# A change to a kernel

A Trainium2 kernel in raw Bass for eight cores. Each change is traced through the code before it is run; then its result is given, and at the end why.

## The inputs

From the reference program:

~~~python
D_MODEL = 1024
BATCH = 8
SEQ = 2048
DEPTH = 1
CHUNK = 64
Q_BLOCK = 128
N_MEM = 256
N_DIFF_HEADS = 4
DIFF_V_DIM = D_MODEL // 2 // N_DIFF_HEADS
DIFF_QK_DIM = DIFF_V_DIM // 2
N_FOX_HEADS = 4
FOX_HEAD_DIM = D_MODEL // 2 // N_FOX_HEADS
N_CROSS_HEADS = 4
CROSS_HEAD_DIM = D_MODEL // N_CROSS_HEADS
N_BUCKETS = 32
MAX_DISTANCE = 128
N_GROUPS = 4
EXPERTS_PER_GROUP = 4
N_EXPERTS = N_GROUPS * EXPERTS_PER_GROUP
TOP_K_IN_GROUP = 2
D_EXPERT = D_MODEL // 2
FORGET_BIAS_INIT = 2.0
EPS = 1e-6
NEG_INF = -1e30
DIFF_WIDTH = N_DIFF_HEADS * DIFF_V_DIM
FOX_WIDTH = N_FOX_HEADS * FOX_HEAD_DIM
MIX_WIDTH = DIFF_WIDTH + FOX_WIDTH
COL_SIZES = [
    N_DIFF_HEADS * 2 * DIFF_QK_DIM,
    N_DIFF_HEADS * 2 * DIFF_QK_DIM,
    DIFF_WIDTH,
    FOX_WIDTH,
    FOX_WIDTH,
    FOX_WIDTH,
    N_FOX_HEADS,
]
IN_COLS = sum(COL_SIZES)
SPLITS = [int(v) for v in np.cumsum(COL_SIZES)[:-1]]
def setup_inputs(seed: int = 0) -> dict:
    key = jax.random.key(seed)
    ks = iter(jax.random.split(key, 48))
    L, D = DEPTH, D_MODEL
    def nrm(shape, scale):
        return scale * jax.random.normal(next(ks), shape, jnp.float32)
    def gain(shape):
        return 1.0 + nrm(shape, 0.02)
    return {
        "x": nrm((BATCH, SEQ, D), 1.0),
        "mem": nrm((BATCH, N_MEM, D), 1.0),
        "rel_bias": nrm((N_BUCKETS, N_DIFF_HEADS), 0.5),
        "norm_mix_g": gain((L, D)),
        "w_in": nrm((L, D, IN_COLS), D ** -0.5),
        "b_forget": FORGET_BIAS_INIT + nrm((L, N_FOX_HEADS), 0.1),
        "diff_q_norm_g": gain((L, DIFF_QK_DIM)),
        "diff_k_norm_g": gain((L, DIFF_QK_DIM)),
        "diff_lambda_q1": nrm((L, DIFF_QK_DIM), 0.1),
        "diff_lambda_k1": nrm((L, DIFF_QK_DIM), 0.1),
        "diff_lambda_q2": nrm((L, DIFF_QK_DIM), 0.1),
        "diff_lambda_k2": nrm((L, DIFF_QK_DIM), 0.1),
        "diff_subln_g": gain((L, DIFF_V_DIM)),
        "fox_q_norm_g": gain((L, FOX_HEAD_DIM)),
        "fox_k_norm_g": gain((L, FOX_HEAD_DIM)),
        "fox_out_norm_g": gain((L, FOX_HEAD_DIM)),
        "w_out": nrm((L, MIX_WIDTH, D), MIX_WIDTH ** -0.5),
        "norm_cross_g": gain((L, D)),
        "norm_mem_g": gain((L, D)),
        "w_cq": nrm((L, D, D), D ** -0.5),
        "w_ckv": nrm((L, D, 2 * D), D ** -0.5),
        "cross_q_norm_g": gain((L, CROSS_HEAD_DIM)),
        "cross_k_norm_g": gain((L, CROSS_HEAD_DIM)),
        "w_co": nrm((L, D, D), D ** -0.5),
        "norm_ffn_g": gain((L, D)),
        "w_group_router": nrm((L, D, N_GROUPS), D ** -0.5),
        "b_group_router": nrm((L, N_GROUPS), 0.01),
        "w_expert_router": nrm((L, D, N_EXPERTS), D ** -0.5),
        "b_expert_router": nrm((L, N_EXPERTS), 0.01),
        "w_exp_gate": nrm((L, N_EXPERTS, D, D_EXPERT), D ** -0.5),
        "w_exp_up": nrm((L, N_EXPERTS, D, D_EXPERT), D ** -0.5),
        "w_exp_down": nrm((L, N_EXPERTS, D_EXPERT, D), D_EXPERT ** -0.5),
    }
~~~

## The kernel

This version passes the check below. Parts that the changes do not touch are left out, as marked.

~~~python
import math
from contextlib import ExitStack
import numpy as np
import concourse.bass as bass
import concourse.mybir as mybir
from concourse.bass_utils import run_bass_kernel_spmd
F32 = mybir.dt.float32
BF16 = mybir.dt.bfloat16
AF = mybir.ActivationFunctionType
ALU = mybir.AluOpType
AX = mybir.AxisListType
S = 2048
D = 1024
NT = 16
NEG = -30000.0
EPS = 1e-6
LAM_INIT = 0.8 - 0.6 * math.exp(0.0)
class Signal:
    def __init__(self, nc, name, counted):
        self.sem = nc.alloc_semaphore(name)
        self.name = name
        self.count = 0
        self.table = {}
        self.counted = counted
    def at(self, *event, by=1):
        self.count += by
        self.table[event] = self.count
        return self.sem
    def no(self, *event):
        if self.counted is None:
            return 0
        return self.counted[self.name][event]
    def all(self):
        if self.counted is None:
            return 0
        return max(self.counted[self.name].values())
class Stream:
    def __init__(self, engine):
        self.e = engine
        self.passed = {}
    def wait_ge(self, signal, value):
        if value > self.passed.get(signal.name, 0):
            self.passed[signal.name] = value
            self.e.wait_ge(signal.sem, value)
def _t5_bucket_np(rel):
    nb = 16
    max_exact = 8
    ret = (rel > 0).astype(np.int32) * nb
    n = np.abs(rel)
    nf = np.maximum(n, 1).astype(np.float32)
    large = max_exact + (np.log(nf / np.float32(max_exact)) / np.float32(math.log(128 / max_exact))
                         * np.float32(nb - max_exact)).astype(np.int32)
    large = np.minimum(large, nb - 1)
    return ret + np.where(n < max_exact, n, large)
B_ID, B_BLK, B_ONE, B_STRI, B_IOTA, B_MF, B_MD = (128 * i for i in range(7))
F_TRI, F_ONE = 0, 128
P_PP, P_LAM, P_BF, P_RT, P_C15, P_GAIN, P_RB = 0, 10, 266, 270, 290, 294, 550
P_W = 554
NSLOT, PER = 4, 12
NTILE = NSLOT * PER
R_IOTA, R_STRI, R_TOK, R_PRI, R_THR, R_LT, R_P = 0, 128, 256, 288, 292, 308, 564
R_W = 566
def _make_consts():
    p = np.arange(128)[:, None]
    f = np.arange(128)[None, :]
    ones = np.ones((128, 128), dtype=np.float32)
    half = np.concatenate([(p == f), ((p // 64) == (f // 64)), ones, (p < f), f * ones, np.where(p <= f, 0.0, NEG),
                           np.where((p >= 64) & (f < 64), NEG, 0.0)], axis=1).astype(np.float32)
    full = np.concatenate([(p <= f), ones], axis=1).astype(np.float32)
    line = np.zeros((32, 384), dtype=np.float32)
    line[_t5_bucket_np((127 - np.arange(384)).astype(np.int32)), np.arange(384)] = 1.0
    return half, full, line
def _make_route_consts():
    c = np.zeros((128, R_W), dtype=np.float32)
    p = np.arange(128)[:, None]
    c[:, R_IOTA:R_IOTA + 128] = np.arange(128)
    c[:, R_STRI:R_STRI + 128] = p < np.arange(128)
    c[:, R_TOK:R_TOK + 32] = np.arange(32) % 16
    c[:, R_PRI:R_PRI + 4] = 4 - np.arange(4)
    c[:, R_THR:R_THR + 16] = 128 * np.arange(16)
    c[:, R_LT:R_LT + 256] = (np.arange(16)[None, :] < np.arange(16)[:, None]).reshape(1, 256)
    c[:, R_P:R_P + 1] = p
    c[:, R_P + 1:R_P + 2] = p + 1
    return c
def moe_tiles():
    return [(slot * PER + pos, slot) for pos in range(PER) for slot in range(NSLOT) if slot * PER + pos < NTILE - 1]
def head_cols(H):
    if H < 4:
        return (H * 128, 512 + H * 128, 1024 + H * 128)
    h = H - 4
    return (1536 + h * 128, 2048 + h * 128, 2560 + h * 128)
PAIRS = [(4, 5), (6, 7), (0, 0), (1, 1), (2, 2), (3, 3)]
FOX = 2
STEPS = [(I, j) for I in range(4) for j in range(4 * I + 4)]
# ... lines 95 to 104 left out
    def head(f):
        return [("A", f, tg) for tg in range(4)]
    def memory(k):
        return [("mA", 2 * k), ("mA", 2 * k + 1)]
    def values(k):
        return [("mV", k, 0), ("mV", k, 1)]
    chunks = sum([head(f) for f in range(12)], []) + memory(0) + head(12) + head(13) + memory(1) + head(14) + values(0) + head(15) + values(1)
    after = {2: [("gate", 1)], 4: [("biasT",)], 8: [("split",)], 12: [("turnk", 0)], 14: [("turnk", 1)], 16: [("turnq", 0)], 18: [("turnq", 1)]}
    last = None
    for n, st in enumerate(chunks):
# ... lines 115 to 117 left out
        last = st if st[0] != "mV" else None
        walk += after.get(n, [])
    return walk
def attention_walk():
    steps = [(p, n) for p in range(6) for n in range(len(STEPS))]
    walk = []
    later = []
    ended = []
    last = None
    for k in range(len(steps) + 2):
        if k < len(steps):
            walk.append(("S",) + steps[k])
        if k >= 2:
            p, n = steps[k - 2]
            I, j = STEPS[n]
            if j == 0 and ended and ended[0] != last:
                walk.append(("T",) + ended.pop(0))
            walk.append(("AV", p, n))
            if j == 4 * I + 3:
                last = (p, I)
                walk.append(("O", p, I))
                later.append([4, "R", p, I])
                if I == 3:
# ... lines 141 to 151 left out
CONVERTS = [8, 30]
# ... lines 153 to 172 left out
def cross_walk():
    units = [(tg, h) for tg in range(4) for h in range(4)]
    walk = []
    for u in range(17):
        if u < 16:
            walk.append(("S",) + units[u])
        if u >= 1:
            walk.append(("AV",) + units[u - 1])
    return walk
def numbered(walk, kinds):
    return {st: k for k, st in enumerate([st for st in walk if st[0] in kinds])}
def build_program(counted=None):
    nc = bass.Bass("TRN2", target_bir_lowering=False)
    def din(name, shape):
        return nc.dram_tensor(name, list(shape), F32, kind="ExternalInput").ap()
# ... lines 188 to 204 left out
    out_d = nc.dram_tensor("out", [S, D], F32, kind="ExternalOutput").ap()
    wgu_d = nc.dram_tensor("wgu", [16 * 128, 8192], BF16, kind="Internal").ap()
    wdn_d = nc.dram_tensor("wdn", [16 * 128, 4096], BF16, kind="Internal").ap()
    y_d = nc.dram_tensor("yrows", [(NTILE - 1) * 128, D], F32, kind="Internal").ap()
    bt_d = nc.dram_tensor("btline", [128 * 1536], F32, kind="Internal").ap()
    h_d = nc.dram_tensor("hrows", [S, D], BF16, kind="Internal").ap()
    es = ExitStack()
    def sb(name, shape, dt=F32):
        return es.enter_context(nc.sbuf_tensor(name, list(shape), dt))
# ... lines 214 to 233 left out
    bta = sb("bt", [128, 2048], BF16)
# ... lines 235 to 241 left out
    ident, blk, ones = half[:, B_ID:B_ID + 128], half[:, B_BLK:B_BLK + 128], half[:, B_ONE:B_ONE + 128]
# ... lines 243 to 249 left out
    ET = [eta[:, 1024 * i:1024 * (i + 1)] for i in range(4)]
    wring = [wrall[:, 4096 * i:4096 * (i + 1)] for i in range(3)]
    wslot = [wrall[:, 1024 * i:1024 * (i + 1)] for i in range(12)]
    wcq = [wring[1][:, 0:2048], wring[1][:, 2048:4096], aux[:, 0:2048], aux[:, 2048:4096]]
    hT = mixT
    qT = big[:, 0:16384].rearrange("p (h s) -> p h s", s=S)
    kT = big[:, 16384:32768].rearrange("p (h s) -> p h s", s=S)
    vaug = big[:, 32768:49408].rearrange("p (t h w) -> p t h w", h=8, w=130)
    kaug, qaug = aux[:, 0:2048], aux[:, 2048:4096]
    oF = aux[:, 4096:6144].bitcast(F32)
    BTh, BTl = (bta[:, 1024 * i:1024 * (i + 1)].rearrange("p (h q) -> p h q", q=256) for i in range(2))
    memT = aux[:, 4096:6144].rearrange("p (c n) -> p c n", n=256)
    augk = aux[:, 6144:8192].rearrange("p (t n) -> p t n", n=128)
    augq = eta[:, 0:2048].rearrange("p (t n) -> p t n", n=128)
    wv = [big[:, 16384 + 4096 * i:16384 + 4096 * (i + 1)] for i in range(2)]
    xst = [big[:, 24576 + 2048 * i:24576 + 2048 * (i + 1)].bitcast(F32) for i in range(4)]
    BTf = big[:, 6144:8192].bitcast(F32).rearrange("p (h q) -> p h q", q=256)
    btl = big[:, 8192:8192 + 3072].bitcast(F32).rearrange("p (h v) -> p h v", v=384)
    rbB = rsa[0:32, 0:512].rearrange("p (h n) -> p h n", n=128)
    gB = bta[:].bitcast(F32)
# ... lines 270 to 274 left out
    psall = nc.alloc_psum_tensor("ps", [128, 4096], F32)
# ... lines 276 to 279 left out
    def pair(b):
        return psall[:, 512 * b:512 * (b + 2)].rearrange("p (c q) -> p c q", q=512)
    accAB = psall[:, 2048:3072].rearrange("p (c q) -> p c q", q=512)[:, :, 0:390].rearrange("p c (t w) -> p c t w", w=130)
    accC = ps[6][:, 0:260].rearrange("p (c w) -> p c w", w=130)
    def acc(c, t):
        return ps[4 + c][:, 130 * t:130 * t + 129] if t < 3 else ps[6][:, 130 * c:130 * c + 129]
# ... lines 286 to 292 left out
    NY = len(yb)
    xrow = [aux[:, 1024 * i:1024 * (i + 1)] for i in range(4)]
    hrow = ET + [vflat[:, 0:1024], vflat[:, 1024:2048]]
    NH = len(hrow)
# ... lines 297 to 305 left out
    RT = rsb[0]
    RU = rsb[1]
# ... lines 308 to 311 left out
    def signal(name):
        s = Signal(nc, name, counted)
        signals.append(s)
        return s
# ... lines 316 to 340 left out
    bias_done = signal("bias_done")
# ... lines 342 to 349 left out
    exp_done = signal("exp_done")
# ... lines 351 to 358 left out
    res_added = signal("res_added")
    cq_mm = signal("cq_mm")
    cq_sq = signal("cq_sq")
    cq_ss = signal("cq_ss")
    cq_rstd = signal("cq_rstd")
    cq_out = signal("cq_out")
    cs_mm = signal("cs_mm")
    cs_exp = signal("cs_exp")
    cv_mm = signal("cv_mm")
    cv_recip = signal("cv_recip")
    cv_out = signal("cv_out")
    route_mm = signal("route_mm")
    route_v = signal("route_v")
    route_a = signal("route_a")
    rank_mm = signal("rank_mm")
    table_mm = signal("table_mm")
    rows_zeroed = signal("rows_zeroed")
    rows_turned = signal("rows_turned")
    xT_done = signal("xT_done")
# ... lines 378 to 408 left out
    s_use = numbered(walk, ("S",))
# ... lines 410 to 415 left out
    def cq_bank(u):
        return 2 + 2 * (u % 2) if u < NT - 6 else 2 * ((u - (NT - 6)) % 3)
    cwalk = cross_walk()
    c_use = numbered(cwalk, ("S",))
    c_back = {k: st[1:] for st, k in c_use.items()}
    norms = [(0, t) for t in range(NT)] + [(1, t) for t in range(2)] + [(2, t) for t in range(NT)] + [(3, t) for t in range(NT)]
    norm_no = {st: n for n, st in enumerate(norms)}
    norm_dst = [hT, memT, hT2, hT2]
    def norm_row(stage, t):
        return xrow[t % 4] if stage == 3 else xn[norm_no[stage, t] % 2]
    def norm_src(stage, t):
        return xst[norm_no[stage, t] % 4] if stage < 2 else xres[:, t, :]
    def heads(p):
        return PAIRS[p] if p < FOX else PAIRS[p][:1]
    out_third = [2, 0]
    tiles = moe_tiles()
    n_sent = len(tiles)
    def bc4(ap2):
        return ap2.unsqueeze(2).broadcast_to([128, NT, 4])
    pri = rcst[:, R_PRI:R_PRI + 4].unsqueeze(1).broadcast_to([128, NT, 4])
    mg, eg, sel, m1 = (RT[:, 64 * i:64 * (i + 1)].rearrange("p (t g) -> p t g", g=4) for i in range(4))
    m2 = RT[:, 256:320].rearrange("p (t g) -> p t g", g=4)
# ... lines 438 to 443 left out
    def sp_program(sp):
        e = sp.e
        def load_rows(stage, t):
            n = norm_no[stage, t]
            if n >= 4:
                sp.wait_ge(row_scaled, row_scaled.no(*norms[n - 4]))
            src = x_d if stage == 0 else mem_d
            e.dma_start(out=xst[n % 4], in_=src[t * 128:(t + 1) * 128, :]).then_inc(got_x[n % 4].at(stage, t, by=16), 16)
        def load_gain(stage):
            e.dma_start(out=gains[stage], in_=norm_gain[stage].partition_broadcast(128)).then_inc(got_gain[stage].at(by=16), 16)
# ... lines 454 to 456 left out
        for t in range(2, 10):
            load_rows(0, t)
        sp.wait_ge(line_done, line_done.all())
        e.dma_start(out=bt_d.rearrange("(p r) -> p r", r=1536), in_=btl.rearrange("p h v -> p (h v)")).then_inc(line_stored.at(by=16), 16)
        for t in range(10, NT):
            load_rows(0, t)
        sp.wait_ge(line_stored, line_stored.all())
        for h in range(4):
            e.dma_start(out=BTf[:, h, :],
                        in_=bt_d[127:127 + 128 * 1535].rearrange("(p r) -> p r", r=1535)[:, 384 * h:384 * h + 256]).then_inc(got_bias.at(h, by=16), 16)
        load_gain(1)
        load_rows(1, 0)
        load_rows(1, 1)
        e.dma_start(out=rcst[:], in_=rcst_d[:, :]).then_inc(got_rcst.at(by=16), 16)
        sp.wait_ge(aug_turned, aug_turned.all())
        sp.wait_ge(proj_mm, proj_mm.all())
        load_gain(2)
        for p in range(6):
            sp.wait_ge(score_mm, score_mm.no(p, len(STEPS) - 1))
            if p == 5:
                load_gain(3)
            for H in heads(p):
                for t in (H, H + 8):
                    e.dma_start(out=xres[:, t, :], in_=x_d[t * 128:(t + 1) * 128, :]).then_inc(got_xres[t].at(by=16), 16)
        for t in range(NT):
            sp.wait_ge(row_scaled, row_scaled.no(3, t))
            e.dma_start(out=h_d[t * 128:(t + 1) * 128, :], in_=xrow[t % 4]).then_inc(row_stored[t % 4].at(t, by=16), 16)
        for i, (a, slot) in enumerate(tiles):
            sp.wait_ge(y_lower, y_lower.no(i))
            sp.wait_ge(y_upper, y_upper.no(i))
            e.dma_start(out=y_d[a * 128:(a + 1) * 128, :], in_=yb[i % NY]).then_inc(sent[i % NY].at(i, by=16), 16)
        sp.wait_ge(out_stored, out_stored.all())
    def pool_program(po):
        e = po.e
        def load_f(f):
            if f >= 12:
                po.wait_ge(proj_mm, proj_mm.no("A", f - 12, 3))
            e.dma_start(out=wslot[f % 12], in_=wqk_d[f]).then_inc(got_f[f % 12].at(f, by=16), 16)
        def load_third(k, src, what):
            e.dma_start(out=wring[k], in_=src).then_inc(got_third[k].at(*what, by=16), 16)
        def convert(n):
            ex, k = divmod(n, 3)
            dst = wgu_d[ex * 128:(ex + 1) * 128, k * 4096:(k + 1) * 4096] if k < 2 else wdn_d[ex * 128:(ex + 1) * 128, :]
            e.dma_start(out=dst, in_=w_exp_d[ex][:, k * 4096:(k + 1) * 4096]).then_inc(converted.at(n, by=16), 16)
        e.dma_start(out=half[:], in_=half_d[:, :]).then_inc(got_half.at(by=16), 16)
        e.dma_start(out=wv[0], in_=wvp_d[0]).then_inc(got_wv[0].at(by=16), 16)
# ... lines 503 to 534 left out
                convert(done)
                done += 1
            if f == 13:
                po.wait_ge(proj_mm, proj_mm.no("mA", 3))
                load_third(2, w_out_d[0], ("out", 0))
        load_third(0, w_out_d[1], ("out", 1))
        po.wait_ge(proj_mm, proj_mm.all())
        for h in range(2):
            e.dma_start(out=wcq[h], in_=w_cq_d[h]).then_inc(got_cq[h].at(by=16), 16)
        for st in walk:
            if st[0] == "AV":
                pace = st
            elif st[0] == "convert":
                po.wait_ge(value_mm, value_mm.no(pace[1], pace[2]))
                convert(st[1])
                if pace[1] == FOX and got_cq[2].count == 0:
                    for h in range(2, 4):
                        e.dma_start(out=wcq[h], in_=w_cq_d[h]).then_inc(got_cq[h].at(by=16), 16)
        for st in qwalk:
            if st[0] == "res":
# ... lines 555 to 564 left out
        def load_gu(i):
            a, slot = tiles[i]
            e.indirect_dma_start(out=wgu[slot], out_offset=None, in_=wgu_d, in_offset=bass.IndirectOffsetOnAxis(ap=idxw[:, a:a + 1], axis=0),
                                 bounds_check=last_weight, oob_is_err=False).then_inc(got_gu[slot].at(i, by=16), 16)
        def load_dn(i):
            a, slot = tiles[i]
            e.indirect_dma_start(out=wdn[slot], out_offset=None, in_=wdn_d, in_offset=bass.IndirectOffsetOnAxis(ap=idxw[:, a:a + 1], axis=0),
                                 bounds_check=last_weight, oob_is_err=False).then_inc(got_dn[slot].at(i, by=16), 16)
        def gather(i):
            a, _ = tiles[i]
            if i >= NH:
                po.wait_ge(rows_turned, rows_turned.no(i - NH))
            e.indirect_dma_start(out=hrow[i % NH], out_offset=None, in_=h_d, in_offset=bass.IndirectOffsetOnAxis(ap=idxt[:, a:a + 1], axis=0),
                                 bounds_check=last_token, oob_is_err=False).then_inc(got_rows[i % NH].at(i, by=16), 16)
        po.wait_ge(row_turned, row_turned.all())
        po.wait_ge(row_ss, row_ss.all())
# ... lines 581 to 617 left out
        for t in range(NT):
            if t >= 4:
                po.wait_ge(tail_added, tail_added.no(t - 4, 1))
            for k in range(2):
                e.indirect_dma_start(out=tail[2 * (t % 4) + k], out_offset=None, in_=y_d,
                                     in_offset=bass.IndirectOffsetOnAxis(ap=idxy[:, 16 * k + t:16 * k + t + 1], axis=0),
                                     bounds_check=last_y, oob_is_err=False).then_inc(got_tail[t % 4].at(t, k, by=16), 16)
    def pe_program(pe):
        e = pe.e
        def turn(stage, t):
            n = norm_no[stage, t]
            b = n % 2
            pe.wait_ge(row_scaled, row_scaled.no(stage, t))
            if stage == 2 and t >= 1:
                pe.wait_ge(col_stored, col_stored.no(*norms[n - 1]))
            elif n >= 2:
                pe.wait_ge(col_stored, col_stored.no(*norms[n - 2]))
            for c in range(8):
                i = e.transpose(out=psb[7 if stage == 2 else 6 + b][:, c * 128:(c + 1) * 128], in_=norm_row(stage, t)[:, c * 128:(c + 1) * 128], identity=ident)
            i.then_inc(row_turned.at(stage, t), 1)
        def wait_bank(st):
            u = p_use[st]
            if 2 <= u < 4:
                pe.wait_ge(line_done, line_done.all())
            elif u >= 4:
                b = p_back[u - 4]
                if b[0] == "V":
                    pe.wait_ge(v_out, v_out.no(*b[1:]))
                else:
                    pe.wait_ge(proj_out, proj_out.no(b))
            return ps[u % 4]
        flf = fl[:].rearrange("p t h -> p (t h)")
        pe.wait_ge(got_half, got_half.all())
        for st in start:
# ... lines 652 to 745 left out
        pe.wait_ge(aug_done, aug_done.all())
        pe.wait_ge(bias_done, bias_done.all())
        for st in walk:
            if st[0] == "S":
                _, p, n = st
                I, j = STEPS[n]
                i0 = max(4 * I, j)
                nb = 4 * I + 4 - i0
                ncol = nb * 128
                k = s_use[st]
                if k >= 2:
                    pe.wait_ge(exp_done, exp_done.no(*s_back[k - 2][1:]))
                dst = psS[k % 2]
                keys, cols = slice(j * 128, (j + 1) * 128), slice(i0 * 128, i0 * 128 + ncol)
                if p >= FOX:
                    near = max(0, min(nb, 2 - (i0 - j)))
                    for c in range(2):
                        rows = slice(64 * c, 64 * c + 64)
                        i = e.matmul(dst[:, c, 0:ncol], lhsT=kT[rows, PAIRS[p][0], keys], rhs=qT[rows, PAIRS[p][0], cols], start=True, stop=(near == 0))
                    if near:
                        off = (i0 - j) * 128
                        for part in (BTh, BTl):
                            for c in range(2):
                                i = e.matmul(dst[:, c, 0:near * 128], lhsT=ident, rhs=part[:, PAIRS[p][0], off:off + near * 128], start=False, stop=(part is BTl))
                else:
                    for c, H in enumerate(PAIRS[p]):
                        e.matmul(dst[:, c, 0:ncol], lhsT=kT[:, H, keys], rhs=qT[:, H, cols], start=True, stop=False)
                    for c, H in enumerate(PAIRS[p]):
                        r0 = 32 * (H - 4)
                        i = e.matmul(dst[:, c, 0:ncol], lhsT=kaug[r0:r0 + 32, keys], rhs=qaug[r0:r0 + 32, cols], start=False, stop=(i0 != j))
                    if i0 == j:
                        for c in range(2):
                            i = e.matmul(dst[:, c, 0:128], lhsT=ident, rhs=maskf, start=False, stop=True)
                i.then_inc(score_mm.at(p, n), 1)
            elif st[0] == "AV":
                _, p, n = st
                I, j = STEPS[n]
                i0 = max(4 * I, j)
                pe.wait_ge(exp_done, exp_done.no(p, n))
                g = group_no[p, I]
                et = ET[s_use["S", p, n] % 4].rearrange("p (c q) -> p c q", q=512)
                for t in range(i0 - 4 * I, 4):
                    i = 4 * I + t
                    if j == 0 and g >= 1 and t in (0, 3):
                        pe.wait_ge(acc_out, acc_out.no(*groups[g - 1], t))
                    for c in range(2):
                        m = e.matmul(acc(c, t), lhsT=et[:, c, (i - i0) * 128:(i - i0 + 1) * 128], rhs=vaug[:, j, PAIRS[p][c], 0:129],
                                     start=(j == 0 and (t == 0 or (t == 3 and c == 0))), stop=(j == i and (t == 2 or (t == 3 and c == 1))))
# ... lines 794 to 802 left out
        def residual(which, t, hf):
            u = t * 2 + hf
            third = out_third[hf]
            ring = 2 if which == 0 else 3
            if u < 2:
                pe.wait_ge(got_third[third], got_third[third].no("out" if which == 0 else "co", hf))
            if u >= ring:
                pe.wait_ge(res_added, res_added.no(which, (u - ring) // 2, (u - ring) % 2))
            wsl = wring[third].rearrange("p (c n) -> p c n", n=512)
            for c in range(8):
                i = e.matmul(ps[u % ring], lhsT=mixT[:, c, t * 128:(t + 1) * 128], rhs=wsl[:, c, :], start=(c == 0), stop=(c == 7))
            i.then_inc(res_mm.at(which, t, hf), 1)
        pe.wait_ge(mixed, mixed.all())
        pe.wait_ge(acc_out, acc_out.all())
        for st in qwalk:
# ... lines 818 to 850 left out
        for st in cwalk:
# ... lines 852 to 890 left out
        pe.wait_ge(res_added, res_added.all())
        pe.wait_ge(route_v, route_v.no("mask"))
        e.matmul(ps[1][:, 0:272], lhsT=stri, rhs=maskb, start=True, stop=False)
        for t in range(NT):
# ... lines 895 to 905 left out
        def turn_rows(i):
            pe.wait_ge(got_rows[i % NH], got_rows[i % NH].no(i))
            if i >= 1:
                pe.wait_ge(xT_done, xT_done.no(i - 1))
            for c in range(8):
                m = e.transpose(out=psb[6][:, c * 128:(c + 1) * 128], in_=hrow[i % NH][:, c * 128:(c + 1) * 128], identity=ident)
            m.then_inc(rows_turned.at(i), 1)
# ... lines 913 to 951 left out
    def act_program(ac):
        e = ac.e
        def rows(stage, t):
            n = norm_no[stage, t]
            if stage < 2:
# ... lines 957 to 961 left out
            total, root = (sm[:, 2 * (n % 4) + i:2 * (n % 4) + i + 1] for i in range(2))
            e.activation(out=junk, in_=norm_src(stage, t), func=AF.Square, accum_out=total).then_inc(row_ss.at(stage, t), 1)
            ac.wait_ge(row_ss, row_ss.no(stage, t))
            e.activation(out=root, in_=total, func=AF.Ln, scale=1.0 / D, bias=EPS).then_inc(row_rstd.at("ln", stage, t), 1)
            ac.wait_ge(row_rstd, row_rstd.no("ln", stage, t))
            e.activation(out=root, in_=root, func=AF.Exp, scale=-0.5).then_inc(row_rstd.at(stage, t), 1)
        flf = fl[:].rearrange("p t h -> p (t h)")
        first = [(st[1], st[2]) for st in start if st[0] == "row"]
# ... lines 970 to 975 left out
        for st in start:
            if st[0] == "row":
                if ahead:
                    rows(*ahead.pop(0))
            elif st[0] == "bias":
                ac.wait_ge(made_lam, made_lam.no("sums"))
                e.activation(out=lams[:, 2:4], in_=lams[:, 0:2], func=AF.Exp).then_inc(lam_exp.at(), 1)
            elif st[0] == "V":
                _, t, hf = st
                ac.wait_ge(proj_mm, proj_mm.no(*st))
                e.activation(out=vaug[:, t, 4 * hf:4 * hf + 4, 0:128], in_=ps[p_use[st] % 4].rearrange("p (h n) -> p h n", n=128),
                             func=AF.Copy).then_inc(v_out.at(t, hf), 1)
            elif st[0] == "gate" and st[1] == 0:
                ac.wait_ge(gate_pre, gate_pre.all())
                e.activation(out=flf, in_=flf, func=AF.Exp, scale=-1.0).then_inc(gate_log.at("exp"), 1)
                ac.wait_ge(gate_log, gate_log.no("exp"))
                e.activation(out=flf, in_=flf, func=AF.Ln, bias=1.0).then_inc(gate_log.at("log"), 1)
            elif st[0] in ("A", "mA"):
                q = q_use[st]
                ac.wait_ge(proj_mm, proj_mm.no(*st))
                if q >= 2:
                    ac.wait_ge(ss_mm, ss_mm.no(q_back[q - 2]))
                e.activation(out=sqb[q % 2], in_=ps[p_use[st] % 4], func=AF.Square).then_inc(sq_done.at(st), 1)
            elif st[0] == "B":
                a = st[1]
# ... lines 1001 to 1008 left out
                rs = rsb[q % 2][:, 0:cols]
                e.activation(out=rs, in_=ps[5 + 2 * (q % 2)][:, 0:cols], func=AF.Ln, scale=1.0 / width, bias=EPS).then_inc(rstd.at("ln", a), 1)
                ac.wait_ge(rstd, rstd.no("ln", a))
                e.activation(out=rs, in_=rs, func=AF.Exp, scale=-0.5).then_inc(rstd.at(a), 1)
        ac.wait_ge(aug_turned, aug_turned.all())
        for st in walk:
            if st[0] == "S":
# ... lines 1016 to 1022 left out
                et = ET[k % 4].rearrange("p (c q) -> p c q", q=512)
                e.activation(out=et[:, :, 0:ncol], in_=psS[k % 2][:, :, 0:ncol], func=AF.Exp).then_inc(exp_done.at(p, n), 1)
            elif st[0] == "R":
                _, p, I = st
# ... lines 1027 to 1029 left out
                if g >= 1:
                    b = groups[g - 1]
                    ac.wait_ge(on_done, on_done.no(*b))
                e.activation(out=hss[:, 8:8 + 4 * nh], in_=hss[:, 0:4 * nh], func=AF.Ln, scale=1.0 / 128, bias=EPS).then_inc(head_root.at("ln", p, I), 1)
                ac.wait_ge(head_root, head_root.no("ln", p, I))
                e.activation(out=hss[:, 8:8 + 4 * nh], in_=hss[:, 8:8 + 4 * nh], func=AF.Exp, scale=-0.5).then_inc(head_root.at(p, I), 1)
        for st in qwalk:
            if st[0] == "row":
                rows(2, st[1])
            elif st[0] == "qS":
# ... lines 1040 to 1042 left out
                if u >= 1:
                    ac.wait_ge(cq_ss, cq_ss.no(*cq_back[u - 1]))
                e.activation(out=sqa[:].rearrange("p (b n) -> p b n", n=512), in_=pair(cq_bank(u)), func=AF.Square).then_inc(cq_sq.at(tg, h), 1)
            elif st[0] == "qB":
                _, tg, h = st
                u = cq_use["qA", tg, h]
                ac.wait_ge(cq_ss, cq_ss.no(tg, h))
                if u >= 2:
                    ac.wait_ge(cq_out, cq_out.no(*cq_back[u - 2]))
                e.activation(out=rsb[u % 2], in_=ps[6], func=AF.Ln, scale=1.0 / 256, bias=EPS).then_inc(cq_rstd.at("ln", tg, h), 1)
                ac.wait_ge(cq_rstd, cq_rstd.no("ln", tg, h))
                e.activation(out=rsb[u % 2], in_=rsb[u % 2], func=AF.Exp, scale=-0.5).then_inc(cq_rstd.at(tg, h), 1)
        ac.wait_ge(row_turned, row_turned.no(2, NT - 1))
        ac.wait_ge(cq_out, cq_out.all())
        for st in cwalk:
            if st[0] == "S":
# ... lines 1059 to 1061 left out
                if u >= 4:
                    ac.wait_ge(cv_mm, cv_mm.no(*c_back[u - 4]))
                e.activation(out=ET[u % 4].rearrange("p (m n) -> p m n", n=512), in_=pair(0), func=AF.Exp).then_inc(cs_exp.at(tg, h), 1)
            elif st[0] == "AV":
                _, tg, h = st
                u = c_use["S", tg, h]
                ac.wait_ge(cv_mm, cv_mm.no(tg, h))
                if u >= 2:
                    ac.wait_ge(cv_out, cv_out.no(*c_back[u - 2]))
                e.activation(out=rsb[u % 2], in_=ps[4 + 3 * (u % 2)], func=AF.Ln).then_inc(cv_recip.at("ln", tg, h), 1)
                ac.wait_ge(cv_recip, cv_recip.no("ln", tg, h))
                e.activation(out=rsb[u % 2], in_=rsb[u % 2], func=AF.Exp, scale=-1.0).then_inc(cv_recip.at(tg, h), 1)
        for t in range(NT):
            rows(3, t)
        ac.wait_ge(route_v, route_v.no("eg"))
        e.activation(out=eg, in_=eg, func=AF.Exp).then_inc(route_a.at("eg"), 1)
        ac.wait_ge(route_v, route_v.no("dd"))
        e.activation(out=e2, in_=dd, func=AF.Exp).then_inc(route_a.at("e2"), 1)
        ac.wait_ge(route_v, route_v.no("A"))
        e.activation(out=V1[:, :, 0:NTILE], in_=A1, func=AF.Copy, scale=rcst[:, R_P + 1:R_P + 2]).then_inc(route_a.at("VP"), 1)
        def store_xT(i):
            ac.wait_ge(rows_turned, rows_turned.no(i))
            if i >= 2:
                ac.wait_ge(gu_mm, gu_mm.no(i - 2, 1))
            e.activation(out=xTb[i % 2], in_=psb[6].rearrange("p (c n) -> p c n", n=128), func=AF.Copy).then_inc(xT_done.at(i), 1)
        ac.wait_ge(route_v, route_v.all())
        store_xT(0)
        for i in range(n_sent + 1):
            if i < n_sent:
                ac.wait_ge(gu_mm, gu_mm.no(i, 0))
                if i >= 2:
                    ac.wait_ge(a_done, a_done.no(i - 2))
                e.activation(out=sil[i % 2], in_=ps[i % 2][:], func=AF.Silu).then_inc(silu_done.at(i), 1)
                if i + 1 < n_sent:
                    store_xT(i + 1)
            if i >= 1:
                ac.wait_ge(down_mm, down_mm.no(i - 1, 0))
                if i - 1 >= NY:
                    ac.wait_ge(sent[(i - 1) % NY], sent[(i - 1) % NY].no(i - 1 - NY))
                e.activation(out=yb[(i - 1) % NY][:, 0:512], in_=ps[4][:], func=AF.Copy).then_inc(y_lower.at(i - 1), 1)
        for t in range(NT):
            ac.wait_ge(tail_added, tail_added.no(t, 1))
            e.dma_start(out=out_d[t * 128:(t + 1) * 128, :], in_=xres[:, t, :]).then_inc(out_stored.at(t, by=16), 16)
    def dve_program(dv):
        e = dv.e
        def scale_row(stage, t):
            n = norm_no[stage, t]
            dv.wait_ge(got_gain[stage], got_gain[stage].all())
            if n >= 2:
                dv.wait_ge(row_turned, row_turned.no(*norms[n - 2]))
            if stage == 3 and t >= 4:
                dv.wait_ge(row_stored[t % 4], row_stored[t % 4].no(t - 4))
            root = sm[:, 2 * (n % 4) + 1:2 * (n % 4) + 2]
            dv.wait_ge(row_rstd, row_rstd.no(stage, t))
            e.scalar_tensor_tensor(out=norm_row(stage, t), in0=norm_src(stage, t), scalar=root, in1=gains[stage],
                                   op0=ALU.mult, op1=ALU.mult).then_inc(row_scaled.at(stage, t), 1)
        def store_cols(stage, t):
            b = 1 if stage == 2 else norm_no[stage, t] % 2
            dv.wait_ge(row_turned, row_turned.no(stage, t))
            e.tensor_copy(out=norm_dst[stage][:, :, t * 128:(t + 1) * 128],
                          in_=psb[6 + b].rearrange("p (c n) -> p c n", n=128)).then_inc(col_stored.at(stage, t), 1)
        def parameters():
            dv.wait_ge(got_par, got_par.all())
            e.tensor_copy(out=rbB, in_=par[0:32, P_RB:P_RB + 4].unsqueeze(2).broadcast_to([32, 4, 128])).then_inc(made_lam.at("rbB"), 1)
            for lo, hi, f in ((0, 1, 64 ** -0.5), (2, 3, 128 ** -0.5), (6, 8, 256 ** -0.5)):
                e.tensor_scalar(out=pp[:, lo:hi], in0=pp[:, lo:hi], scalar1=f, scalar2=None, op0=ALU.mult).then_inc(made_lam.at("pp", lo), 1)
            e.tensor_scalar(out=gfree[0], in0=gfree[0], scalar1=1.0 - LAM_INIT, scalar2=None, op0=ALU.mult).then_inc(made_lam.at("gain"), 1)
            for k in range(2):
                e.tensor_tensor(out=lamw[:, 2 * k, :], in0=lamw[:, 2 * k, :], in1=lamw[:, 2 * k + 1, :], op=ALU.mult).then_inc(made_lam.at("prod", k), 1)
            dv.wait_ge(made_lam, made_lam.no("prod", 1))
            e.reduce_sum(out=lams[:, 0:1], in_=lamw[:, 0, :], axis=AX.X).then_inc(made_lam.at("sum0"), 1)
            e.reduce_sum(out=lams[:, 1:2], in_=lamw[:, 2, :], axis=AX.X).then_inc(made_lam.at("sums"), 1)
        def split_decay():
# ... lines 1135 to 1138 left out
            for r in range(3):
                e.tensor_copy(out=k4[:, :, :, r], in_=cumL[:]).then_inc(aug_set.at("part", r), 1)
                dv.wait_ge(aug_set, aug_set.no("part", r))
                if r < 2:
                    e.tensor_tensor(out=cumL[:], in0=cumL[:], in1=k4[:, :, :, r], op=ALU.subtract).then_inc(aug_set.at("rest", r), 1)
                    dv.wait_ge(aug_set, aug_set.no("rest", r))
            for r in range(3):
                e.tensor_scalar(out=q4[:, :, :, 3 + r], in0=k4[:, :, :, r], scalar1=-1.0, scalar2=None, op0=ALU.mult).then_inc(aug_set.at("minus", r), 1)
        for st in start:
# ... lines 1148 to 1151 left out
            elif st[0] == "bias":
# ... lines 1153 to 1156 left out
                dv.wait_ge(lam_exp, lam_exp.all())
                e.tensor_tensor(out=lams[:, 4:5], in0=lams[:, 2:3], in1=lams[:, 3:4], op=ALU.subtract).then_inc(made_lam.at("diff"), 1)
                dv.wait_ge(made_lam, made_lam.no("diff"))
                e.tensor_scalar(out=lams[:, 5:6], in0=lams[:, 4:5], scalar1=-1.0, scalar2=-LAM_INIT, op0=ALU.mult, op1=ALU.add).then_inc(made_lam.at("lam"), 1)
            elif st[0] == "biasT":
                dv.wait_ge(got_bias, got_bias.all())
                for h in range(4):
                    e.tensor_scalar(out=BTf[:, h, :], in0=BTf[:, h, :], scalar1=par[:, P_C15 + h:P_C15 + h + 1], scalar2=None, op0=ALU.subtract).then_inc(bias_done.at("far", h), 1)
                dv.wait_ge(bias_done, bias_done.no("far", 3))
                e.tensor_tensor(out=BTf[:, :, 0:128], in0=BTf[:, :, 0:128], in1=maskd.unsqueeze(1).broadcast_to([128, 4, 128]), op=ALU.add).then_inc(bias_done.at("mask"), 1)
                dv.wait_ge(bias_done, bias_done.no("mask"))
                e.tensor_copy(out=BTh, in_=BTf).then_inc(bias_done.at("high"), 1)
                dv.wait_ge(bias_done, bias_done.no("high"))
                e.tensor_tensor(out=BTl, in0=BTf, in1=BTh, op=ALU.subtract).then_inc(bias_done.at("low"), 1)
            elif st[0] == "gate" and st[1] == 0:
                dv.wait_ge(gate_mm, gate_mm.no("logit"))
                e.tensor_tensor(out=fl[:], in0=ps[4][:, 0:64].rearrange("p (t h) -> p t h", h=4),
                                in1=par[:, P_BF:P_BF + 4].unsqueeze(1).broadcast_to([128, NT, 4]), op=ALU.add).then_inc(gate_pre.at(), 1)
            elif st[0] == "gate" and st[1] == 1:
                dv.wait_ge(gate_mm, gate_mm.no("cum"))
                e.tensor_copy(out=cumL[:].rearrange("p t h -> p (t h)"), in_=ps[4][:, 64:128]).then_inc(gate_sum.at("cum"), 1)
            elif st[0] == "split":
                split_decay()
# ... lines 1180 to 1204 left out
        for st in walk:
            if st[0] == "O":
                _, p, I = st
                g = (p, I)
                def after(what):
                    dv.wait_ge(head_v, head_v.no(g, what))
                nh = len(heads(p))
                r4 = rcp[:].rearrange("p (c t) -> p c t", t=4)
                dv.wait_ge(value_mm, value_mm.no(p, STEPS.index((I, 4 * I + 3))))
                e.reciprocal(out=r4[:, :, 0:3], in_=accAB[:, :, :, 128]).then_inc(head_v.at(g, "r0"), 1)
                e.reciprocal(out=r4[:, :, 3], in_=accC[:, :, 128]).then_inc(head_v.at(g, "r"), 1)
# ... lines 1216 to 1244 left out
        def add_residual(which, t, hf):
            u = t * 2 + hf
            dv.wait_ge(got_xres[t], got_xres[t].all())
            dv.wait_ge(res_mm, res_mm.no(which, t, hf))
            xr = xres[:, t, hf * 512:(hf + 1) * 512]
            e.tensor_tensor(out=xr, in0=ps[u % (2 if which == 0 else 3)], in1=xr, op=ALU.add).then_inc(res_added.at(which, t, hf), 1)
        for st in qwalk:
# ... lines 1252 to 1267 left out
        for st in cwalk:
            if st[0] == "AV":
# ... lines 1270 to 1272 left out
                e.tensor_tensor(out=mixT[:, 2 * h:2 * h + 2, tg * 512:(tg + 1) * 512], in0=pair(2 + 3 * (u % 2)),
                                in1=rsb[u % 2].unsqueeze(1).broadcast_to([128, 2, 512]), op=ALU.mult).then_inc(cv_out.at(tg, h), 1)
        for t in range(NT + 2):
            if t < NT:
# ... lines 1277 to 1286 left out
        def after(what):
            dv.wait_ge(route_v, route_v.no(what))
        def first_of_max(mask, values, top, what):
            e.tensor_reduce(out=top, in_=values, axis=AX.X, op=ALU.max).then_inc(route_v.at(what, "max"), 1)
            dv.wait_ge(route_v, route_v.no(what, "max"))
            e.tensor_tensor(out=mask, in0=values, in1=bc4(top), op=ALU.is_equal).then_inc(route_v.at(what, "eq"), 1)
            dv.wait_ge(route_v, route_v.no(what, "eq"))
            e.tensor_tensor(out=mask, in0=mask, in1=pri, op=ALU.mult).then_inc(route_v.at(what, "pri"), 1)
            dv.wait_ge(route_v, route_v.no(what, "pri"))
            e.tensor_reduce(out=tmp1, in_=mask, axis=AX.X, op=ALU.max).then_inc(route_v.at(what, "best"), 1)
            dv.wait_ge(route_v, route_v.no(what, "best"))
            e.tensor_tensor(out=mask, in0=mask, in1=bc4(tmp1), op=ALU.is_equal).then_inc(route_v.at(what), 1)
# ... lines 1299 to 1320 left out
        e.tensor_tensor(out=maskb[:, 0:256].rearrange("p (t e) -> p t e", e=16), in0=M12[:, 0], in1=M12[:, 1], op=ALU.add).then_inc(route_v.at("mask"), 1)
# ... lines 1322 to 1432 left out
_CACHE = {}
def _rows(w, n):
    return w.reshape(8, 128, n).transpose(1, 0, 2).reshape(128, 8 * n)
def kernel(**inputs):
# ... lines 1437 to 1446 left out
    par[:, 0] = np.tile(p["diff_q_norm_g"], 2)
    par[:, 1] = np.tile(p["diff_k_norm_g"], 2)
# ... lines 1449 to 1484 left out
~~~

## The check

Each version is built for the chip and then run in the instruction-level simulator with its race detector on. The run must end, and the outputs must be finite and agree with the reference within bounds. A version can fail by a data race, a semaphore race, a deadlock, NaN or inf, wrong values, a read of memory that it has not written, or a refusal by the build. The simulator fills memory that was never written with NaN and refuses most reads of bytes that still belong to an earlier tile. The race detector takes semaphore waits and drains, with what follows from them, as order. Queue order serves between TensorE's matmuls and transposes, except in the row-tile case below; on another engine it does not order a compute instruction's write after an earlier compute instruction's read, whatever the distance. It also counts as data races, when nothing orders them, two engines on one PSUM bank and 32-partition quadrant, reads included; two matmuls from different row tiles of one tiling mode into one bank and quadrant; and two Pool instructions in which different Q7 cores both read or both write the same 16 partitions, the cores being counted from each operand's start partition. A wait on an engine's compute instruction covers its earlier compute instructions. Most reads of SBUF or PSUM bytes last written under another tensor's name are refused, padding included.

## Change 1, to the kernel above

~~~diff
--- before.py
+++ after.py
@@ -124,11 +124,11 @@
     later = []
     ended = []
     last = None
-    for k in range(len(steps) + 2):
+    for k in range(len(steps) + 3):
         if k < len(steps):
             walk.append(("S",) + steps[k])
-        if k >= 2:
-            p, n = steps[k - 2]
+        if k >= 3:
+            p, n = steps[k - 3]
             I, j = STEPS[n]
             if j == 0 and ended and ended[0] != last:
                 walk.append(("T",) + ended.pop(0))
@@ -257,7 +257,7 @@
     vaug = big[:, 32768:49408].rearrange("p (t h w) -> p t h w", h=8, w=130)
     kaug, qaug = aux[:, 0:2048], aux[:, 2048:4096]
     oF = aux[:, 4096:6144].bitcast(F32)
-    BTh, BTl = (bta[:, 1024 * i:1024 * (i + 1)].rearrange("p (h q) -> p h q", q=256) for i in range(2))
+    eB = bta[:].bitcast(F32).rearrange("p (h q) -> p h q", q=256)
     memT = aux[:, 4096:6144].rearrange("p (c n) -> p c n", n=256)
     augk = aux[:, 6144:8192].rearrange("p (t n) -> p t n", n=128)
     augq = eta[:, 0:2048].rearrange("p (t n) -> p t n", n=128)
@@ -365,6 +365,8 @@
     cs_mm = signal("cs_mm")
     cs_exp = signal("cs_exp")
     cv_mm = signal("cv_mm")
+    bias_exp = signal("bias_exp")
+    near_done = signal("near_done")
     cv_recip = signal("cv_recip")
     cv_out = signal("cv_out")
     route_mm = signal("route_mm")
@@ -425,6 +427,11 @@
         return xrow[t % 4] if stage == 3 else xn[norm_no[stage, t] % 2]
     def norm_src(stage, t):
         return xst[norm_no[stage, t] % 4] if stage < 2 else xres[:, t, :]
+    def near_cols(p, n):
+        I, j = STEPS[n]
+        i0 = max(4 * I, j)
+        near = max(0, min(4 * I + 4 - i0, 2 - (i0 - j))) if p >= FOX else 0
+        return 128 * near, 128 * (i0 - j)
     def heads(p):
         return PAIRS[p] if p < FOX else PAIRS[p][:1]
     out_third = [2, 0]
@@ -541,8 +548,17 @@
         po.wait_ge(proj_mm, proj_mm.all())
         for h in range(2):
             e.dma_start(out=wcq[h], in_=w_cq_d[h]).then_inc(got_cq[h].at(by=16), 16)
+        po.wait_ge(bias_exp, bias_exp.all())
         for st in walk:
-            if st[0] == "AV":
+            if st[0] == "S":
+                _, p, n = st
+                cols, off = near_cols(p, n)
+                if cols:
+                    near = ET[s_use[st] % 4].rearrange("p (c q) -> p c q", q=512)[:, :, 0:cols]
+                    po.wait_ge(exp_done, exp_done.no(p, n))
+                    e.tensor_tensor(out=near, in0=near, in1=eB[:, PAIRS[p][0], off:off + cols].unsqueeze(1).broadcast_to([128, 2, cols]),
+                                    op=ALU.mult).then_inc(near_done.at(p, n), 1)
+            elif st[0] == "AV":
                 pace = st
             elif st[0] == "convert":
                 po.wait_ge(value_mm, value_mm.no(pace[1], pace[2]))
@@ -758,15 +774,9 @@
                 dst = psS[k % 2]
                 keys, cols = slice(j * 128, (j + 1) * 128), slice(i0 * 128, i0 * 128 + ncol)
                 if p >= FOX:
-                    near = max(0, min(nb, 2 - (i0 - j)))
                     for c in range(2):
                         rows = slice(64 * c, 64 * c + 64)
-                        i = e.matmul(dst[:, c, 0:ncol], lhsT=kT[rows, PAIRS[p][0], keys], rhs=qT[rows, PAIRS[p][0], cols], start=True, stop=(near == 0))
-                    if near:
-                        off = (i0 - j) * 128
-                        for part in (BTh, BTl):
-                            for c in range(2):
-                                i = e.matmul(dst[:, c, 0:near * 128], lhsT=ident, rhs=part[:, PAIRS[p][0], off:off + near * 128], start=False, stop=(part is BTl))
+                        i = e.matmul(dst[:, c, 0:ncol], lhsT=kT[rows, PAIRS[p][0], keys], rhs=qT[rows, PAIRS[p][0], cols], start=True, stop=True)
                 else:
                     for c, H in enumerate(PAIRS[p]):
                         e.matmul(dst[:, c, 0:ncol], lhsT=kT[:, H, keys], rhs=qT[:, H, cols], start=True, stop=False)
@@ -781,7 +791,10 @@
                 _, p, n = st
                 I, j = STEPS[n]
                 i0 = max(4 * I, j)
-                pe.wait_ge(exp_done, exp_done.no(p, n))
+                if near_cols(p, n)[0]:
+                    pe.wait_ge(near_done, near_done.no(p, n))
+                else:
+                    pe.wait_ge(exp_done, exp_done.no(p, n))
                 g = group_no[p, I]
                 et = ET[s_use["S", p, n] % 4].rearrange("p (c q) -> p c q", q=512)
                 for t in range(i0 - 4 * I, 4):
@@ -985,6 +998,9 @@
                 ac.wait_ge(proj_mm, proj_mm.no(*st))
                 e.activation(out=vaug[:, t, 4 * hf:4 * hf + 4, 0:128], in_=ps[p_use[st] % 4].rearrange("p (h n) -> p h n", n=128),
                              func=AF.Copy).then_inc(v_out.at(t, hf), 1)
+            elif st[0] == "biasT":
+                ac.wait_ge(bias_done, bias_done.no("mask"))
+                e.activation(out=eB, in_=BTf, func=AF.Exp).then_inc(bias_exp.at(), 1)
             elif st[0] == "gate" and st[1] == 0:
                 ac.wait_ge(gate_pre, gate_pre.all())
                 e.activation(out=flf, in_=flf, func=AF.Exp, scale=-1.0).then_inc(gate_log.at("exp"), 1)
@@ -1164,10 +1180,6 @@
                     e.tensor_scalar(out=BTf[:, h, :], in0=BTf[:, h, :], scalar1=par[:, P_C15 + h:P_C15 + h + 1], scalar2=None, op0=ALU.subtract).then_inc(bias_done.at("far", h), 1)
                 dv.wait_ge(bias_done, bias_done.no("far", 3))
                 e.tensor_tensor(out=BTf[:, :, 0:128], in0=BTf[:, :, 0:128], in1=maskd.unsqueeze(1).broadcast_to([128, 4, 128]), op=ALU.add).then_inc(bias_done.at("mask"), 1)
-                dv.wait_ge(bias_done, bias_done.no("mask"))
-                e.tensor_copy(out=BTh, in_=BTf).then_inc(bias_done.at("high"), 1)
-                dv.wait_ge(bias_done, bias_done.no("high"))
-                e.tensor_tensor(out=BTl, in0=BTf, in1=BTh, op=ALU.subtract).then_inc(bias_done.at("low"), 1)
             elif st[0] == "gate" and st[1] == 0:
                 dv.wait_ge(gate_mm, gate_mm.no("logit"))
                 e.tensor_tensor(out=fl[:], in0=ps[4][:, 0:64].rearrange("p (t h) -> p t h", h=4),
~~~

### Trace

1. The hunks in order:
   - `attention_walk`: the lag from "S" to "AV" goes from 2 steps to 3.
   - Aliases: `BTh, BTl` (bf16 halves of `bta`) become `eB`, an fp32 view [128,4,256] of all of `bta`.
   - Two signals are added, `bias_exp` and `near_done`, with a helper `near_cols`.
   - Pool: one wait on `bias_exp`, then per near step an in-place multiply of `ET[k%4]` by `eB`.
   - PE scores: the bias matmuls are removed and the q·k matmul gets `stop=True`.
   - PE "AV": near steps wait on `near_done`, the others on `exp_done`.
   - ACT "biasT": Exp of `BTf` into `eB`.
   - DVE "biasT": the "high" and "low" writes are removed.

2. Lag 3. `STEPS` has 4+8+12+16 = 40 entries, and 6 pairs give 240 steps. `range(len(steps)+3)` ends at k=242, whose AV is step 239, so every step gets its AV. First trips: S0, S1, S2, S3 AV0, S4 AV1. Does the four-slot ring hold? S4 reuses slot 0, and AV0 is before S4 on PE. S(k) on PE waits for `s_back[k-2]`, and its bank pair `psS[k%2]` is free once that exp is done. The ACT wait before overwriting `ET[k%4]` is in left-out lines; a wait for AV k-4 would create no cycle, since AV(k-4) precedes S(k) on PE. No fault follows from the printed lines.

3. Pool against PE: can there be a deadlock? At S(k) Pool waits `exp_done` k, which needs S(k) on PE and, through the ring, AV(k-4). That AV needs `near_done` k-4, issued earlier on Pool. For a convert, Pool waits `value_mm` of `pace`, at least three steps back, whose multiply has been issued earlier. The chain always goes backwards. The first `po.wait_ge(bias_exp, bias_exp.all())` needs ACT's "biasT", which lies in the start phase, before the attention loop. No cycle.

4. Near columns by hand. Step (0,0): i0=0, four blocks, near=2, so cols=256 and off=0. Step (0,3): i0=3, one block, near=1, cols=128, off=0. Step (1,3): i0=4, near=1, off=128. Step (1,2): i0-j=2, cols=0. Last step (3,15): i0=15, near=1, cols=128, off=0. These are the columns the removed matmuls used. exp(s+b)=exp(s)·exp(b), and a mask of -30000 becomes 0 in `eB`. The unmasked exponent is of a score between normalised q and k, scaled by `64 ** -0.5`, so it should not overflow in any ordinary case. The values agree.

5. Operands of the multiply. `out=near, in0=near` is bf16 in SBUF, and `eB[...]` is fp32 in SBUF broadcast over c: [128,2,cols] throughout. Both inputs start at partition 0. The Trainium skill's GPSIMD page says Pool cannot touch PSUM; no operand is there. Core k serves partitions 16k to 16k+15 of each such instruction, so two multiplies do not cross cores. The element shape of `eB` is 4·256=1024 fp32, the 4096 bytes per partition that `bta` has.

6. ET hand-over. Pool waits `exp_done`, then increments `near_done`; PE waits that before AV. Exp is before the multiply, so the columns past `cols` are covered as well. A later exp into the slot that waits for AV is thereby after the multiply. Closed by `pe.wait_ge(near_done, near_done.no(p, n))`.

7. PE scores. For each c the contraction uses rows 64c to 64c+63, a different row tile, but `dst[:, 0]` and `dst[:, 1]` are different banks. Each group is one matmul with start and stop, so no accumulation is left open.

8. ACT "biasT". It waits `bias_done.no("mask")`, which covers DVE's add into `BTf[:, :, 0:128]` and the four "far" operations before it. Any earlier DVE reads of `gB` would be covered if they precede it on DVE. Does anyone overwrite `BTf` (part of `qT` head 3) during this Exp? A projection output is scaled with `rstd`, an ACT result; for a "B" issued after "biasT", a wait on that result covers the earlier Exp. The DVE lines are left out, so this is not settled further, but the printed structure points to order.

9. Readers of `bta` at the end. Formerly `BTh` and `BTl` were last read by PE in the score matmuls, and `score_mm` marked the end of those reads. Now the last reader of `eB` is Pool, after `exp_done`, which is after `score_mm`. Who next writes `bta`? The alias `gB = bta[:].bitcast(F32)` is one gain row, 1024 fp32. SP does, at p=5: `sp.wait_ge(score_mm, score_mm.no(p, len(STEPS) - 1))` and then `load_gain(3)`, a DMA into `gains[3]`.

10. Is `gains[3]` `gB`? The list is left out. The gate is informative: it is held until the last score of the last pair. `qT` and `kT` rows go to `xres` in that same loop, `kaug`/`qaug` end with the Fox pairs p<2, and the buffer that otherwise falls free at exactly that moment is the bias table. The fit is strong though not printed.

11. On that reading, run the last trip. PE finishes S(5,39) and `score_mm` reaches its value; SP issues the gain DMA. ACT only then runs Exp on (5,39). Pool waits that `exp_done` and reads `eB[:, 3, 0:128]`. Step (5,39) is near (step 4), so this read always exists. No wait of SP names `near_done`, and Pool's read waits nothing of SP's DMA. The read and the DMA write of the same `bta` bytes are unordered. Step (5,38), with i0=14 and j=14, is exposed too, since `score_mm` says nothing of its multiply.

12. Weighing. Slots, shapes, legality and the mathematics close. What remains is the reuse of `bta` for the stage 3 gain, whose guard still names the old PE reader while the reader is now Pool. The detector would report it whatever the timing; gain values could also spoil probabilities, but the race is met first. The doubt is the left-out binding of `gains[3]`. Forecast: a data race on `bta` between SP's gain load and Pool's last multiplies.

Verdict before the run: it fails with a data race (chance of passing: 14 in 100).

### Result

The version failed with a data race.

~~~text
RaceCondition: Single-core race (core 0)
WRITE(bt) without proper synchronization with prior op READ(bt) which is Pool instruction #151, but this WRITE is only synchronized with Pool instructions through #149. The current op is SDMA packets on HWDGE queue of SP (qSPDynamicHW) engines 0,1,2,3,4,5,6,7,8,9,10,11,12,13,14,15 (#41 on engine 0).
Prior Instruction I-560 :  PL TensorTensor out=[dt.bfloat16@et_set+1024:[[4096, 128], [512, 2], [1, 256]]] in=[dt.bfloat16@et_set+1024:[[4096, 128], [512, 2], [1, 256]], dt.float32@bt_set+768:[[1024, 128], [0, 2], [1, 256]]] op=AluOpType.mult  update:S[near_done]++1
Current Instruction I-108 :  SP DMACopy out=[dt.float32@bt_set:[[1024, 128], [1, 1024]]] in=[dt.float32@norm_ffn_g_set:[[0, 128], [1, 1024]]] queue=qSPDynamicHW mode=Copy oob_is_err=True cce_op=AluOpType.bypass single_packet=False ant_dge_precooked=True  update:S[got_gain3]+=16
~~~

## Trying a fix

Step 11 found this: SP's "load_gain(3)" writes "bt" behind "score_mm" alone. Pool #151 reads "bt_set+768" at "et_set+1024", slot 237 % 4 = 1, so it is step (5,37); SP is ordered through #149, (5,35). SP must await Pool's last multiply, (5,39).

~~~diff
--- before.py
+++ after.py
@@ -482,4 +482,5 @@
             sp.wait_ge(score_mm, score_mm.no(p, len(STEPS) - 1))
             if p == 5:
+                sp.wait_ge(near_done, near_done.no(p, len(STEPS) - 1))
                 load_gain(3)
             for H in heads(p):
~~~

Step (5,39) has 128 near columns, so its "near_done" count exists and is the last one. Waiting for it covers every earlier Pool read of "eB". No cycle arises: that multiply needs only scores, exps and earlier Pool work, none of which waits for the stage 3 gain or the last "xres" loads. The left-out wait before the exp overwrites an "ET" slot, and later phases hidden by the early stop, remain the risk. Chance of passing: 84 in 100.

The patched version passed the check.

The run confirms the order and that no fault sits behind it in the simulator; on a chip it was not run. The patch cures the fault. It also holds the `xres` loads of p=5, row tiles 3 and 11, behind the multiply, which they do not need. The forecast's "needs only scores, exps and earlier Pool work" is too narrow: PE issues the score of (5,39) only after the "AV" steps up to (5,35), some of which also wait for `acc_out`. None of these waits for SP's last loads, so there is still no cycle.

## Why change 1 failed

The rule comes from the check: a DMA's write needs an order, through semaphore waits or drains and what follows from them, after another engine's last read of the same bytes. Before the change that reader was PE, and SP's wait on `score_mm` covered it. A chip could be harmed too: the Trainium skill's overview says that the engines run in parallel and synchronise only through semaphores, so the gain could replace bias factors before they are read.

The trace in hindsight. The forecast was right, and step 11 decided it. It named steps 38 and 39 of p=5; steps 36 and 37 are exposed as well. Step 10 was an inference, since the binding of `gains[3]` is left out; the message settles it, with `norm_ffn_g_set` written to `bt_set` and `got_gain3` incremented. Steps 2 and 8 also leaned on left-out ACT and DVE lines; the patched version, which adds one wait, shows that the check finds no fault there.

To carry over. When a change moves the last read of a reused buffer to another engine, find the next writer of those bytes, through every alias, and check that its waits, directly or through a chain of other waits, order it after the new reader's completion.
